# A change to a kernel

A Trainium2 kernel in Tile. Each change is traced through the code before it is run; then its result is given, and at the end why.

## The inputs

From the reference program:

~~~python
D_MODEL = 1024
BATCH = 1
SEQ = 512
DEPTH = 2
N_MIXERS = 3
POOL_WINDOWS = (2, 4, 8, 16)
POOL_GROUPS = len(POOL_WINDOWS)
POOL_GROUP_DIM = D_MODEL // POOL_GROUPS
SGU_CHUNK = 128
SGU_WIDTH = D_MODEL
SGU_HEAD_DIM = 128
SGU_HEADS = SGU_WIDTH // SGU_HEAD_DIM
MLA_HEADS = 16
MLA_Q_LORA = 256
MLA_KV_LORA = 128
MLA_NOPE = 128
MLA_ROPE = 64
MLA_V = 128
ROPE_THETA = 10000.0
Q_BLOCK = 128
D_FF = 4 * D_MODEL
RMS_EPS = 1e-6
LN_EPS = 1e-5
MAX_POS_OFFSET = 4096
N_POOL_LAYERS = len(range(0, DEPTH, N_MIXERS))
N_SGU_LAYERS = len(range(1, DEPTH, N_MIXERS))
N_MLA_LAYERS = len(range(2, DEPTH, N_MIXERS))
kernel_name = 'hybrid_pool_sgu_mla_decoder'
~~~

The reference program's inputs, by name, type and shape:

~~~text
x: float32 [1, 512, 1024]
c: float32 [1, 1024]
positions: int32 [1, 512]
ada_w: float32 [2, 1024, 6144]
ada_b: float32 [2, 6144]
norm_mix_g: float32 [2, 1024]
norm_mlp_g: float32 [2, 1024]
pool_w: float32 [1, 4, 256, 256]
pool_scale: float32 [1, 1024]
sgu_w_in: float32 [1, 1024, 2048]
sgu_ln_g: float32 [1, 1024]
sgu_ln_b: float32 [1, 1024]
sgu_w_s: float32 [1, 8, 128, 128]
sgu_b_s: float32 [1, 8, 128]
sgu_w_out: float32 [1, 1024, 1024]
mla_w_dq_dkv: float32 [0, 1024, 448]
mla_q_norm_g: float32 [0, 256]
mla_kv_norm_g: float32 [0, 128]
mla_w_uq: float32 [0, 256, 3072]
mla_w_ukv: float32 [0, 128, 4096]
mla_w_o: float32 [0, 2048, 1024]
mlp_w1: float32 [2, 1024, 4096]
mlp_w2: float32 [2, 4096, 1024]
final_g: float32 [1024]
~~~

## The kernel

This version passes the check below.

~~~python
from contextlib import ExitStack
import concourse.bass as bass
import concourse.tile as tile
from concourse import mybir
from concourse._compat import with_exitstack
F32 = mybir.dt.float32
F32R = mybir.dt.float32r
AF = mybir.ActivationFunctionType
ALU = mybir.AluOpType
PSUM = bass.MemoryType.PSUM
P = 128
D = 1024
S = 512
KD = D // P
FF = 4096
HEADS = 8
RMS_EPS = 1e-6
LN_EPS = 1e-5
V_C, V_ADAB, V_MIX, V_MLP, V_PS, V_FG, V_N = 0, 8, 104, 120, 136, 144, 152
AHEAD = 2
ADA_PE = 3
@with_exitstack
def decoder_kernel(ctx: ExitStack, tc: tile.TileContext, xT, vecs, ada, pool_w, w1, w2, w_v, w_u, w_o, wsT, lnp, bs, out):
    nc = tc.nc
    V, A, G, T = nc.vector, nc.scalar, nc.gpsimd, nc.tensor
    cp = ctx.enter_context(tc.tile_pool(name="cp", bufs=1))
    raws = ctx.enter_context(tc.tile_pool(name="raws", bufs=6))
    wts = ctx.enter_context(tc.tile_pool(name="wts", bufs=2))
    xs = ctx.enter_context(tc.tile_pool(name="xs", bufs=8))
    hs = ctx.enter_context(tc.tile_pool(name="hs", bufs=8))
    gs = ctx.enter_context(tc.tile_pool(name="gs", bufs=10))
    fs = ctx.enter_context(tc.tile_pool(name="fs", bufs=10))
    sm = ctx.enter_context(tc.tile_pool(name="sm", bufs=2))
    ps = ctx.enter_context(tc.tile_pool(name="ps", bufs=6, space=PSUM))
    ps2 = ctx.enter_context(tc.tile_pool(name="ps2", bufs=1, space=PSUM))
    def f32(t):
        return t.bitcast(F32)
    vec = cp.tile([P, V_N], F32, name="vec")
    nc.sync.dma_start(vec, vecs)
    ones = cp.tile([P, P], F32, name="ones")
    V.memset(ones, 1.0)
    ident = cp.tile([P, P], F32, name="ident")
    G.memset(ident, 0.0)
    G.affine_select(out=ident, in_=ident, compare_op=ALU.not_equal, fill=1.0, base=0, pattern=[[-1, P]], channel_multiplier=1)
    edge = cp.tile([P, 16], F32, name="edge")
    for t in range(16):
        G.memset(edge[:, t : t + 1], 1.0 / (t + 1))
    ca = cp.tile([P, KD], F32, name="ca")
    A.activation(ca, vec[:, V_C : V_C + KD], AF.Silu)
    mods = [cp.tile([P, 48], F32, name=f"mods{i}") for i in range(2)]
    scl = [[cp.tile([P, KD], F32, name=f"scl{i}{n}") for n in range(2)] for i in range(2)]
    x = []
    for k in range(KD):
        xk = xs.tile([P, S], F32, name=f"x{k}", tag="x")
        x.append(xk)
    for k in range(KD):
        nc.sync.dma_start(x[k], xT[:, k, :])
    def load(src, shape=(8, 256)):
        r = raws.tile([P, shape[0], shape[1]], F32, name="raw", tag="raw")
        nc.sync.dma_start(r, src)
        return r
    def split(r, shape=(8, 256)):
        h = wts.tile([P, shape[0], shape[1]], F32R, name="wh", tag="wh")
        l = wts.tile([P, shape[0], shape[1]], F32R, name="wl", tag="wl")
        A.activation(h, r, AF.Copy)
        V.tensor_tensor(l, r, f32(h), ALU.subtract)
        return h, l
    class Block:
        def __init__(self, src, shape=(8, 256)):
            self.src, self.shape, self.raw, self.hl = src, shape, None, None
        def fetch(self):
            if self.raw is None:
                self.raw = load(self.src, self.shape)
        def get(self):
            if self.hl is None:
                self.fetch()
                self.hl = split(self.raw, self.shape)
            return self.hl
    def ada_group(i, cg, npe):
        r = [load(ada[i, cg, :, 4 * h : 4 * h + 4, :], (4, 512)) for h in range(2)]
        w = lambda k: r[k // 4][:, k % 4, :]
        pm = ps2.tile([P, 4], F32, name="pm", tag="pm")
        acc = sm.tile([P, 512], F32, name="acc", tag="acc")
        for k in range(npe, KD):
            if k == npe:
                V.tensor_scalar(acc, w(k), ca[:, k : k + 1], None, ALU.mult)
            else:
                V.scalar_tensor_tensor(acc, w(k), ca[:, k : k + 1], acc, ALU.mult, ALU.add)
        for j in range(4):
            c = slice(P * j, P * j + P)
            for k in range(npe):
                T.matmul(pm[:, j : j + 1], w(k)[:, c], ca[:, k : k + 1], start=(k == 0), stop=False)
            T.matmul(pm[:, j : j + 1], acc[:, c], ones[:, 0:1], start=(npe == 0), stop=True)
        V.tensor_tensor(mods[i][:, 4 * cg : 4 * cg + 4], pm, vec[:, V_ADAB + 48 * i + 4 * cg : V_ADAB + 48 * i + 4 * cg + 4], ALU.add)
        sec = cg // 2
        if cg % 2 == 1 and sec in (1, 4):
            n = sec // 4
            g0 = (V_MIX, V_MLP)[n] + 8 * i
            V.scalar_tensor_tensor(scl[i][n], mods[i][:, 8 * sec : 8 * sec + 8], 1.0, vec[:, g0 : g0 + 8], ALU.add, ALU.mult)
    def mod(i, sec, k):
        return mods[i][:, 8 * sec + k : 8 * sec + k + 1]
    def rms_bcast():
        acc = fs.tile([P, S], F32, name="ssacc", tag="f")
        for k in range(KD):
            if k == 0:
                A.activation(acc, x[k], AF.Square)
            else:
                sq = fs.tile([P, S], F32, name="sq", tag="f")
                A.activation(sq, x[k], AF.Square)
                V.tensor_tensor(acc, acc, sq, ALU.add)
        pss = ps2.tile([P, 4], F32, name="pss", tag="pm")
        for t in range(4):
            T.matmul(pss[:, t : t + 1], acc[:, P * t : P * t + P], ones[:, 0:1], start=True, stop=True)
        r = rsqrt(pss, 1.0 / D, RMS_EPS, 4)
        diag = fs.tile([P, 4, P], F32, name="diag", tag="f")
        V.tensor_tensor(
            diag, ident.unsqueeze(1).to_broadcast([P, 4, P]), r.unsqueeze(2).to_broadcast([P, 4, P]), ALU.mult
        )
        pr = ps2.tile([P, S], F32, name="pr", tag="pr")
        T.matmul(pr, ones, diag.rearrange("p a b -> p (a b)"), start=True, stop=True)
        return pr
    def rsqrt(src, mul, eps, n):
        v = sm.tile([P, n], F32, name="rv", tag=f"rv{n}")
        V.tensor_scalar(v, src, mul, eps, ALU.mult, ALU.add)
        q = sm.tile([P, n], F32, name="rq", tag=f"rq{n}")
        A.activation(q, v, AF.Sqrt)
        r = sm.tile([P, n], F32, name="rr", tag=f"rr{n}")
        V.reciprocal(r, q)
        t = sm.tile([P, n], F32, name="rt", tag=f"rt{n}")
        V.tensor_tensor(t, v, r, ALU.mult)
        V.tensor_tensor(t, t, r, ALU.mult)
        V.tensor_scalar(t, t, -0.5, 1.5, ALU.mult, ALU.add)
        V.tensor_tensor(r, r, t, ALU.mult)
        return r
    def split_act(src, k, bias, pool, tag):
        h = pool.tile([P, S], F32R, name=tag + "h", tag=tag + "h")
        l = pool.tile([P, S], F32R, name=tag + "l", tag=tag + "l")
        if bias is None:
            A.activation(h, src, AF.Copy)
            V.tensor_tensor(l, src, f32(h), ALU.subtract)
        else:
            A.activation(h, src, AF.Identity, bias=bias)
            V.scalar_tensor_tensor(l, src, bias, f32(h), ALU.add, ALU.subtract)
        return h, l
    def norm_split(i, n):
        pr = rms_bcast()
        h = []
        for k in range(KD):
            t = fs.tile([P, S], F32, name="ht", tag="f")
            V.scalar_tensor_tensor(t, x[k], scl[i][n][:, k : k + 1], pr, ALU.mult, ALU.mult)
            h.append(split_act(t, k, mod(i, 3 * n, k), hs, "h"))
        return h
    def mm3(o, w, m, first, last):
        (wh, wl), (mh, ml) = w, m
        T.matmul(o, wl, mh, start=first, stop=False)
        T.matmul(o, wh, ml, start=False, stop=False)
        T.matmul(o, wh, mh, start=False, stop=last)
    def cut(hl, k, c):
        return hl[0][:, k, c], hl[1][:, k, c]
    def residual(k, po, gain):
        V.scalar_tensor_tensor(x[k], po, gain, x[k], ALU.mult, ALU.add)
    for cg in (2, 3, 0, 1):
        ada_group(0, cg, ADA_PE)
    pw = Block(pool_w, (8, 256))
    pw.fetch()
    ada_group(0, 4, ADA_PE)
    ada_group(0, 5, ADA_PE)
    pr = rms_bcast()
    gps = cp.tile([P, KD], F32, name="gps")
    V.tensor_tensor(gps, mods[0][:, 16:24], vec[:, V_PS : V_PS + 8], ALU.mult)
    pwh = pw.get()
    for g in range(4):
        win = 2 << g
        pooled = []
        for ct in range(2):
            k = 2 * g + ct
            t = fs.tile([P, S], F32, name="pt", tag="f")
            V.scalar_tensor_tensor(t, x[k], scl[0][0][:, k : k + 1], pr, ALU.mult, ALU.mult)
            h = fs.tile([P, S], F32, name="ph", tag="f")
            A.activation(h, t, AF.Identity, bias=mod(0, 0, k))
            cur, w = h, 1
            while w < win:
                nx = fs.tile([P, S], F32, name="pn", tag="f")
                V.tensor_tensor(nx[:, w:], cur[:, w:], cur[:, : S - w], ALU.add)
                V.tensor_copy(nx[:, :w], cur[:, :w])
                cur, w = nx, 2 * w
            pd = fs.tile([P, S], F32, name="pd", tag="f")
            V.scalar_tensor_tensor(pd, cur, 1.0 / win, h, ALU.mult, ALU.subtract)
            e = win - 1
            V.tensor_tensor(pd[:, :e], cur[:, :e], edge[:, :e], ALU.mult)
            V.tensor_tensor(pd[:, :e], pd[:, :e], h[:, :e], ALU.subtract)
            pooled.append(split_act(pd, k, None, hs, "h"))
        for m in range(2):
            po = ps.tile([P, S], F32, name="po", tag="mm")
            for ct in range(2):
                mm3(po, cut(pwh, 2 * g + ct, slice(P * m, P * m + P)), pooled[ct], ct == 0, ct == 1)
            residual(2 * g + m, po, gps[:, 2 * g + m : 2 * g + m + 1])
    for cg in (8, 9, 6, 7):
        ada_group(0, cg, ADA_PE)
    def mlp(i, extra):
        seq = [("1", b) for b in range(5)]
        for j in range(4):
            seq += [("2", 4 * j + b) for b in range(4)]
            seq += [("1", b) for b in range(4 * j + 5, min(4 * j + 9, 16))]
        blocks = {}
        for kind, b in seq:
            blocks[kind, b] = Block((w1 if kind == "1" else w2)[i, b])
        extra = list(extra)
        per = -(-len(extra) // (len(seq) - 4)) if extra else 0
        at = 0
        h = norm_split(i, 1)
        g = {}
        def prep(n):
            for q in seq[n : n + AHEAD]:
                blocks[q].get()
        n = 0
        for kind, b in seq:
            prep(n)
            n += 1
            hl = blocks[kind, b].get()
            if kind == "1":
                for s in range(2):
                    f = 2 * b + s
                    po = ps.tile([P, S], F32, name="po", tag="mm")
                    for k in range(KD):
                        mm3(po, cut(hl, k, slice(P * s, P * s + P)), h[k], k == 0, k == KD - 1)
                    r = fs.tile([P, S], F32, name="r", tag="f")
                    A.activation(r, po, AF.Relu)
                    q = fs.tile([P, S], F32, name="q", tag="f")
                    G.tensor_tensor(q, r, r, ALU.mult)
                    g[f] = split_act(q, f, None, gs, "g")
            else:
                j, dp = divmod(b, 4)
                for s in range(2):
                    d = 2 * dp + s
                    po = ps.tile([P, S], F32, name="po", tag="mm")
                    for k in range(KD):
                        mm3(po, cut(hl, k, slice(P * s, P * s + P)), g[8 * j + k], k == 0, k == KD - 1)
                    residual(d, po, mod(i, 5, d))
            for _ in range(per):
                if at < len(extra):
                    extra[at]()
                    at += 1
        while at < len(extra):
            extra[at]()
            at += 1
    ex = [lambda cg=cg: ada_group(0, cg, 0) for cg in (10, 11)]
    ex += [lambda cg=cg: ada_group(1, cg, 0) for cg in (2, 3, 0, 1, 4, 5, 8, 9, 6, 7, 10, 11)]
    mlp(0, ex)
    h = norm_split(1, 0)
    lnt = load(lnp.rearrange("(o a b) -> o a b", o=1, a=2).to_broadcast([P, 2, D]), (2, 1024))
    wb = raws.tile([P, 2, HEADS, P], F32, name="wsbs", tag="raw")
    nc.sync.dma_start(wb[:, 0], wsT)
    nc.sync.dma_start(wb[:, 1], bs.rearrange("(o a b) -> o a b", o=1, a=HEADS).to_broadcast([P, HEADS, P]))
    vt = {}
    for ch in range(2):
        vb = [Block(w_v[ch, kh], (4, 512)) for kh in range(2)]
        po = [ps.tile([P, S], F32, name="po", tag="mm") for _ in range(4)]
        for k in range(KD):
            wh, wl = vb[k // 4].get()
            wk = wh[:, k % 4, :], wl[:, k % 4, :]
            for t in range(4):
                c = slice(P * t, P * t + P)
                mm3(po[t], (h[k][0][:, c], h[k][1][:, c]), wk, k == 0, k == KD - 1)
        for t in range(4):
            v = fs.tile([P, S], F32, name="v", tag="f")
            A.activation(v, po[t], AF.Gelu)
            vt[t, ch] = v
    vn = {}
    for t in range(4):
        st = sm.tile([P, 2, V.BN_STATS_DIM], F32, name="st", tag="st")
        for ch in range(2):
            V.bn_stats(st[:, ch, :], vt[t, ch])
        ag = sm.tile([P, V.BN_AGGR_DIM], F32, name="ag", tag="ag")
        V.bn_aggr(ag, st)
        r = rsqrt(ag[:, 1:2], 1.0, LN_EPS, 1)
        for ch in range(2):
            v = vt[t, ch]
            V.tensor_scalar(v, v, ag[:, 0:1], r, ALU.subtract, ALU.mult)
            V.tensor_tensor(v, v, lnt[:, 0, S * ch : S * ch + S], ALU.mult)
            V.tensor_tensor(v, v, lnt[:, 1, S * ch : S * ch + S], ALU.add)
            vn[t, ch] = split_act(v, 0, None, gs, "g")
    u = []
    ub = [Block(w_u[b]) for b in range(4)]
    for b in range(4):
        for q in ub[b : b + AHEAD]:
            q.get()
        for s in range(2):
            po = ps.tile([P, S], F32, name="po", tag="mm")
            for k in range(KD):
                mm3(po, cut(ub[b].get(), k, slice(P * s, P * s + P)), h[k], k == 0, k == KD - 1)
            t = fs.tile([P, S], F32, name="u", tag="f")
            A.activation(t, po, AF.Gelu)
            u.append(t)
    G.affine_select(
        out=wb[:, 0], in_=wb[:, 0], compare_op=ALU.is_ge, fill=0.0, base=0, pattern=[[0, HEADS], [1, P]], channel_multiplier=-1
    )
    wsh = wts.tile([P, HEADS, P], F32R, name="wsh", tag="wh")
    wsl = wts.tile([P, HEADS, P], F32R, name="wsl", tag="wl")
    A.activation(wsh, wb[:, 0], AF.Copy)
    V.tensor_tensor(wsl, wb[:, 0], f32(wsh), ALU.subtract)
    gt = []
    for hd in range(HEADS):
        po = ps.tile([P, S], F32, name="po", tag="mm")
        ch, c0 = hd // 4, P * (hd % 4)
        for t in range(4):
            vh, vl = vn[t, ch]
            mm3(
                po[:, P * t : P * t + P],
                (vh[:, c0 : c0 + P], vl[:, c0 : c0 + P]),
                (wsh[:, hd, :], wsl[:, hd, :]),
                True,
                True,
            )
        V.tensor_tensor(
            po.rearrange("p (a b) -> p a b", a=4), po.rearrange("p (a b) -> p a b", a=4),
            wb[:, 1, hd, :].unsqueeze(1).to_broadcast([P, 4, P]), ALU.add,
        )
        V.tensor_tensor(u[hd], po, u[hd], ALU.mult)
        gt.append(split_act(u[hd], hd, None, hs, "h"))
    ob = [Block(w_o[b]) for b in range(4)]
    for b in range(4):
        for q in ob[b : b + AHEAD]:
            q.get()
        for s in range(2):
            po = ps.tile([P, S], F32, name="po", tag="mm")
            for k in range(KD):
                mm3(po, cut(ob[b].get(), k, slice(P * s, P * s + P)), gt[k], k == 0, k == KD - 1)
            residual(2 * b + s, po, mod(1, 2, 2 * b + s))
    mlp(1, [])
    pr = rms_bcast()
    for k in range(KD):
        o = fs.tile([P, S], F32, name="o", tag="f")
        V.scalar_tensor_tensor(o, x[k], vec[:, V_FG + k : V_FG + k + 1], pr, ALU.mult, ALU.mult)
        nc.sync.dma_start(out[:, k, :], o)
def _lay_out(inp):
    import numpy as np
    def f(name):
        return np.asarray(inp[name], dtype=np.float32)
    def cols(v):
        return v.reshape(-1, P).T
    def tiles(w, kt, ct):
        return w.reshape(kt, P, -1, ct).transpose(2, 1, 0, 3)
    d = {}
    d["xT"] = f("x")[0].T.reshape(KD, P, S).transpose(1, 0, 2)
    d["vecs"] = np.concatenate(
        [cols(f(n)) for n in ("c", "ada_b", "norm_mix_g", "norm_mlp_g", "pool_scale", "final_g")], axis=1
    )
    d["ada"] = np.stack([tiles(w, KD, 512) for w in f("ada_w")])
    d["pool_w"] = f("pool_w")[0].reshape(8, P, 256).transpose(1, 0, 2)
    d["w1"] = np.stack([tiles(w, KD, 256) for w in f("mlp_w1")])
    d["w2"] = np.stack([w.reshape(4, KD, P, 4, 256).transpose(0, 3, 2, 1, 4).reshape(16, P, KD, 256) for w in f("mlp_w2")])
    win = f("sgu_w_in")[0]
    d["w_v"] = win[:, D:].reshape(2, 4, P, 2, 512).transpose(3, 0, 2, 1, 4)
    d["w_u"] = tiles(win[:, :D], KD, 256)
    d["w_o"] = tiles(f("sgu_w_out")[0], KD, 256)
    d["wsT"] = f("sgu_w_s")[0].transpose(2, 0, 1)
    d["lnp"] = np.concatenate([f("sgu_ln_g")[0], f("sgu_ln_b")[0]])
    d["bs"] = f("sgu_b_s")[0].reshape(-1)
    return {k: np.ascontiguousarray(v) for k, v in d.items()}
def kernel(**inputs):
    import concourse.bacc as _bacc
    from concourse.bass_utils import run_bass_kernel_spmd as _run
    nc = _bacc.Bacc("TRN2", target_bir_lowering=False, num_devices=1)
    arrays, args = {}, []
    for name, a in _lay_out(inputs).items():
        arrays[f"in_{name}"] = a
        args.append(nc.dram_tensor(f"in_{name}", a.shape, mybir.dt.from_np(a.dtype), kind="ExternalInput").ap())
    args.append(nc.dram_tensor("out_0", (P, KD, S), F32, kind="ExternalOutput").ap())
    with tile.TileContext(nc) as tc:
        decoder_kernel(tc, *args)
    r = _run(nc, [arrays], core_ids=[0])
    o = r.results[0]["out_0"]
    return o.transpose(2, 1, 0).reshape(1, S, D)
~~~

## The check

Each version is built for the chip and then run in the instruction-level simulator with its race detector on. The run must end, and the outputs must be finite and agree with the reference within bounds. A version can fail by a data race, a semaphore race, a deadlock, NaN or inf, wrong values, a read of memory that it has not written, or a refusal by the build. The simulator fills memory that was never written with NaN and refuses most reads of bytes that still belong to an earlier tile. Tile gives a tile its slot at its first write; tiles of one tag take their slots in the order in which the code first writes them, while other ready work may be reordered; a deadlock over slots is found when the kernel is built.

## Change 1, to the kernel above

~~~diff
--- before.py
+++ after.py
@@ -12,260 +12,342 @@
 D = 1024
 S = 512
 KD = D // P
-FF = 4096
 HEADS = 8
 RMS_EPS = 1e-6
 LN_EPS = 1e-5
+FULL = ((0, S),)
+HALVES = ((0, S // 2), (S // 2, S))
 V_C, V_ADAB, V_MIX, V_MLP, V_PS, V_FG, V_N = 0, 8, 104, 120, 136, 144, 152
+NB_ADA = 24
+def c_sc(n, k):
+    return 24 * n + 2 * k
+def c_sh(n, k):
+    return 24 * n + 2 * k + 1
+def c_g(n, k):
+    return 24 * n + 16 + k
 AHEAD = 2
-ADA_PE = 3
+N_DVE = 4
 @with_exitstack
-def decoder_kernel(ctx: ExitStack, tc: tile.TileContext, xT, vecs, ada, pool_w, w1, w2, w_v, w_u, w_o, wsT, lnp, bs, out):
+def decoder_kernel(ctx: ExitStack, tc: tile.TileContext, xT, vecs, crow, ada0, ada1, pool_w, w1, w2, w_v, w_u, w_o, wsT, lnp, bs, out):
     nc = tc.nc
     V, A, G, T = nc.vector, nc.scalar, nc.gpsimd, nc.tensor
     cp = ctx.enter_context(tc.tile_pool(name="cp", bufs=1))
-    raws = ctx.enter_context(tc.tile_pool(name="raws", bufs=6))
-    wts = ctx.enter_context(tc.tile_pool(name="wts", bufs=2))
+    raws = ctx.enter_context(tc.tile_pool(name="raws", bufs=5))
+    wts = ctx.enter_context(tc.tile_pool(name="wts", bufs=3))
     xs = ctx.enter_context(tc.tile_pool(name="xs", bufs=8))
     hs = ctx.enter_context(tc.tile_pool(name="hs", bufs=8))
     gs = ctx.enter_context(tc.tile_pool(name="gs", bufs=10))
-    fs = ctx.enter_context(tc.tile_pool(name="fs", bufs=10))
+    fs = ctx.enter_context(tc.tile_pool(name="fs", bufs=9))
     sm = ctx.enter_context(tc.tile_pool(name="sm", bufs=2))
     ps = ctx.enter_context(tc.tile_pool(name="ps", bufs=6, space=PSUM))
-    ps2 = ctx.enter_context(tc.tile_pool(name="ps2", bufs=1, space=PSUM))
+    ps2 = ctx.enter_context(tc.tile_pool(name="ps2", bufs=2, space=PSUM))
     def f32(t):
         return t.bitcast(F32)
+    def ftile(name):
+        return fs.tile([P, S], F32, name=name, tag="f")
+    def bank(name):
+        return ps.tile([P, S], F32, name=name, tag="mm")
+    def bank2(name):
+        return ps2.tile([P, S], F32, name=name, tag="pr")
     vec = cp.tile([P, V_N], F32, name="vec")
     nc.sync.dma_start(vec, vecs)
+    x = [xs.tile([P, S], F32, name=f"x{k}", tag="x") for k in range(KD)]
+    for k in range(KD):
+        nc.sync.dma_start(x[k], xT[:, k, :])
     ones = cp.tile([P, P], F32, name="ones")
     V.memset(ones, 1.0)
     ident = cp.tile([P, P], F32, name="ident")
     G.memset(ident, 0.0)
     G.affine_select(out=ident, in_=ident, compare_op=ALU.not_equal, fill=1.0, base=0, pattern=[[-1, P]], channel_multiplier=1)
+    mhalf = cp.tile([P, 4], F32, name="mhalf")
+    G.memset(mhalf, -0.5)
     edge = cp.tile([P, 16], F32, name="edge")
     for t in range(16):
         G.memset(edge[:, t : t + 1], 1.0 / (t + 1))
+    rows = [cp.tile([P, 256], F32, name=f"row{n}") for n in range(2)]
+    for r in rows:
+        G.memset(r, 0.0)
     ca = cp.tile([P, KD], F32, name="ca")
     A.activation(ca, vec[:, V_C : V_C + KD], AF.Silu)
     mods = [cp.tile([P, 48], F32, name=f"mods{i}") for i in range(2)]
     scl = [[cp.tile([P, KD], F32, name=f"scl{i}{n}") for n in range(2)] for i in range(2)]
-    x = []
-    for k in range(KD):
-        xk = xs.tile([P, S], F32, name=f"x{k}", tag="x")
-        x.append(xk)
-    for k in range(KD):
-        nc.sync.dma_start(x[k], xT[:, k, :])
-    def load(src, shape=(8, 256)):
-        r = raws.tile([P, shape[0], shape[1]], F32, name="raw", tag="raw")
+    def mod(i, c):
+        return mods[i][:, c : c + 1]
+    def load(src, a, b):
+        r = raws.tile([P, a, b], F32, name="raw", tag="raw")
         nc.sync.dma_start(r, src)
         return r
-    def split(r, shape=(8, 256)):
-        h = wts.tile([P, shape[0], shape[1]], F32R, name="wh", tag="wh")
-        l = wts.tile([P, shape[0], shape[1]], F32R, name="wl", tag="wl")
-        A.activation(h, r, AF.Copy)
-        V.tensor_tensor(l, r, f32(h), ALU.subtract)
-        return h, l
     class Block:
-        def __init__(self, src, shape=(8, 256)):
-            self.src, self.shape, self.raw, self.hl = src, shape, None, None
+        def __init__(self, src, a=8, b=256):
+            self.src, self.a, self.b, self.raw, self.hl = src, a, b, None, None
         def fetch(self):
             if self.raw is None:
-                self.raw = load(self.src, self.shape)
+                self.raw = load(self.src, self.a, self.b)
         def get(self):
             if self.hl is None:
                 self.fetch()
-                self.hl = split(self.raw, self.shape)
+                a, b, r = self.a, self.b, self.raw
+                h = wts.tile([P, a, b], F32R, name="wh", tag="wh")
+                l = wts.tile([P, a, b], F32R, name="wl", tag="wl")
+                step = -(-a // 2)
+                for q in range(0, a, step):
+                    c = slice(q, min(q + step, a))
+                    A.activation(h[:, c], r[:, c], AF.Copy)
+                    V.tensor_tensor(l[:, c], r[:, c], f32(h)[:, c], ALU.subtract)
+                self.hl = h, l
             return self.hl
-    def ada_group(i, cg, npe):
-        r = [load(ada[i, cg, :, 4 * h : 4 * h + 4, :], (4, 512)) for h in range(2)]
-        w = lambda k: r[k // 4][:, k % 4, :]
-        pm = ps2.tile([P, 4], F32, name="pm", tag="pm")
-        acc = sm.tile([P, 512], F32, name="acc", tag="acc")
-        for k in range(npe, KD):
-            if k == npe:
-                V.tensor_scalar(acc, w(k), ca[:, k : k + 1], None, ALU.mult)
+    def finish_mods(i, b, pm):
+        V.tensor_tensor(mods[i][:, 2 * b : 2 * b + 2], pm, vec[:, V_ADAB + 48 * i + 2 * b : V_ADAB + 48 * i + 2 * b + 2], ALU.add)
+        n, q = divmod(b, 12)
+        if q < 8:
+            g0 = (V_MIX, V_MLP)[n] + 8 * i + q
+            V.scalar_tensor_tensor(scl[i][n][:, q : q + 1], mod(i, 2 * b), 1.0, vec[:, g0 : g0 + 1], ALU.add, ALU.mult)
+    def ada_pe(b):
+        r = load(ada0[b], KD, 256)
+        acc = sm.tile([P, 256], F32, name="acc", tag="acc")
+        for k in range(N_DVE):
+            if k == 0:
+                V.tensor_scalar(acc, r[:, k], ca[:, k : k + 1], None, ALU.mult)
             else:
-                V.scalar_tensor_tensor(acc, w(k), ca[:, k : k + 1], acc, ALU.mult, ALU.add)
-        for j in range(4):
-            c = slice(P * j, P * j + P)
-            for k in range(npe):
-                T.matmul(pm[:, j : j + 1], w(k)[:, c], ca[:, k : k + 1], start=(k == 0), stop=False)
-            T.matmul(pm[:, j : j + 1], acc[:, c], ones[:, 0:1], start=(npe == 0), stop=True)
-        V.tensor_tensor(mods[i][:, 4 * cg : 4 * cg + 4], pm, vec[:, V_ADAB + 48 * i + 4 * cg : V_ADAB + 48 * i + 4 * cg + 4], ALU.add)
-        sec = cg // 2
-        if cg % 2 == 1 and sec in (1, 4):
-            n = sec // 4
-            g0 = (V_MIX, V_MLP)[n] + 8 * i
-            V.scalar_tensor_tensor(scl[i][n], mods[i][:, 8 * sec : 8 * sec + 8], 1.0, vec[:, g0 : g0 + 8], ALU.add, ALU.mult)
-    def mod(i, sec, k):
-        return mods[i][:, 8 * sec + k : 8 * sec + k + 1]
-    def rms_bcast():
-        acc = fs.tile([P, S], F32, name="ssacc", tag="f")
-        for k in range(KD):
-            if k == 0:
-                A.activation(acc, x[k], AF.Square)
-            else:
-                sq = fs.tile([P, S], F32, name="sq", tag="f")
-                A.activation(sq, x[k], AF.Square)
-                V.tensor_tensor(acc, acc, sq, ALU.add)
-        pss = ps2.tile([P, 4], F32, name="pss", tag="pm")
-        for t in range(4):
-            T.matmul(pss[:, t : t + 1], acc[:, P * t : P * t + P], ones[:, 0:1], start=True, stop=True)
-        r = rsqrt(pss, 1.0 / D, RMS_EPS, 4)
-        diag = fs.tile([P, 4, P], F32, name="diag", tag="f")
-        V.tensor_tensor(
-            diag, ident.unsqueeze(1).to_broadcast([P, 4, P]), r.unsqueeze(2).to_broadcast([P, 4, P]), ALU.mult
-        )
-        pr = ps2.tile([P, S], F32, name="pr", tag="pr")
-        T.matmul(pr, ones, diag.rearrange("p a b -> p (a b)"), start=True, stop=True)
-        return pr
+                V.scalar_tensor_tensor(acc, r[:, k], ca[:, k : k + 1], acc, ALU.mult, ALU.add)
+        pr = bank2("prow")
+        for k in range(N_DVE, KD):
+            T.matmul(pr[0:1, 0:256], ca[:, k : k + 1], r[:, k], start=(k == N_DVE), stop=False)
+        T.matmul(pr[0:1, 0:256], ones[:, 0:1], acc, start=(N_DVE == KD), stop=True)
+        row = rows[b % 2]
+        A.activation(row[0:1, :], pr[0:1, 0:256], AF.Copy)
+        pm = pr[:, 256:258]
+        for j in range(2):
+            T.matmul(pm[:, j : j + 1], row[:, P * j : P * j + P], ones[:, 0:1], start=True, stop=True)
+        finish_mods(0, b, pm)
+    cb = cp.tile([P, D], F32, name="cb")
+    def ada_dve(i, src, b):
+        r = load(src, 2, D)
+        pm = sm.tile([P, 2], F32, name="pmv", tag="pmv")
+        for j in range(2):
+            V.scalar_tensor_tensor(r[:, j], r[:, j], 1.0, cb, ALU.mult, ALU.mult, accum_out=pm[:, j : j + 1])
+        finish_mods(i, b, pm)
+    class Norm:
+        def __init__(self):
+            self.acc = ftile("ssacc")
+            self.new = {}
+        def add(self, k, lo, hi, eng=None):
+            if lo not in self.new:
+                self.new[lo] = 1
+                A.activation(self.acc[:, lo:hi], x[k][:, lo:hi], AF.Square)
+                return
+            sq = ftile("sq")
+            A.activation(sq[:, lo:hi], x[k][:, lo:hi], AF.Square)
+            (eng or V).tensor_tensor(self.acc[:, lo:hi], self.acc[:, lo:hi], sq[:, lo:hi], ALU.add)
+        def bcast(self, lo, hi):
+            n = (hi - lo) // P
+            pr = bank2("pr")
+            for t in range(n):
+                T.matmul(pr[:, t : t + 1], self.acc[:, lo + P * t : lo + P * t + P], ones[:, 0:1], start=True, stop=True)
+            r = rsqrt(pr[:, 0:n], 1.0 / D, RMS_EPS, n)
+            diag = ftile("diag")
+            V.tensor_tensor(
+                diag[:, lo:hi].rearrange("p (a b) -> p a b", a=n),
+                ident.unsqueeze(1).to_broadcast([P, n, P]),
+                r.unsqueeze(2).to_broadcast([P, n, P]),
+                ALU.mult,
+            )
+            T.matmul(pr[:, lo:hi], ones, diag[:, lo:hi], start=True, stop=True)
+            return pr
     def rsqrt(src, mul, eps, n):
         v = sm.tile([P, n], F32, name="rv", tag=f"rv{n}")
         V.tensor_scalar(v, src, mul, eps, ALU.mult, ALU.add)
-        q = sm.tile([P, n], F32, name="rq", tag=f"rq{n}")
-        A.activation(q, v, AF.Sqrt)
         r = sm.tile([P, n], F32, name="rr", tag=f"rr{n}")
-        V.reciprocal(r, q)
+        G.tensor_tensor(r, v, mhalf[:, 0:n], ALU.pow)
         t = sm.tile([P, n], F32, name="rt", tag=f"rt{n}")
         V.tensor_tensor(t, v, r, ALU.mult)
         V.tensor_tensor(t, t, r, ALU.mult)
         V.tensor_scalar(t, t, -0.5, 1.5, ALU.mult, ALU.add)
         V.tensor_tensor(r, r, t, ALU.mult)
         return r
-    def split_act(src, k, bias, pool, tag):
-        h = pool.tile([P, S], F32R, name=tag + "h", tag=tag + "h")
-        l = pool.tile([P, S], F32R, name=tag + "l", tag=tag + "l")
-        if bias is None:
-            A.activation(h, src, AF.Copy)
-            V.tensor_tensor(l, src, f32(h), ALU.subtract)
-        else:
-            A.activation(h, src, AF.Identity, bias=bias)
-            V.scalar_tensor_tensor(l, src, bias, f32(h), ALU.add, ALU.subtract)
-        return h, l
-    def norm_split(i, n):
-        pr = rms_bcast()
-        h = []
-        for k in range(KD):
-            t = fs.tile([P, S], F32, name="ht", tag="f")
-            V.scalar_tensor_tensor(t, x[k], scl[i][n][:, k : k + 1], pr, ALU.mult, ALU.mult)
-            h.append(split_act(t, k, mod(i, 3 * n, k), hs, "h"))
-        return h
+    def pair(pool, tag):
+        return tuple(pool.tile([P, S], F32R, name=tag + q, tag=tag + q) for q in "hl")
+    def norm_tile(i, n, k, pr, hl, lo, hi):
+        h, l = hl
+        c = slice(lo, hi)
+        t = ftile("ht")
+        V.scalar_tensor_tensor(t[:, c], x[k][:, c], scl[i][n][:, k : k + 1], pr[:, c], ALU.mult, ALU.mult)
+        A.activation(h[:, c], t[:, c], AF.Identity, bias=mod(i, c_sh(n, k)))
+        V.scalar_tensor_tensor(l[:, c], t[:, c], mod(i, c_sh(n, k)), f32(h)[:, c], ALU.add, ALU.subtract)
+    def split_act(src, hl):
+        h, l = hl
+        A.activation(h, src, AF.Copy)
+        V.tensor_tensor(l, src, f32(h), ALU.subtract)
+        return hl
     def mm3(o, w, m, first, last):
         (wh, wl), (mh, ml) = w, m
         T.matmul(o, wl, mh, start=first, stop=False)
         T.matmul(o, wh, ml, start=False, stop=False)
         T.matmul(o, wh, mh, start=False, stop=last)
-    def cut(hl, k, c):
-        return hl[0][:, k, c], hl[1][:, k, c]
-    def residual(k, po, gain):
-        V.scalar_tensor_tensor(x[k], po, gain, x[k], ALU.mult, ALU.add)
-    for cg in (2, 3, 0, 1):
-        ada_group(0, cg, ADA_PE)
-    pw = Block(pool_w, (8, 256))
+    def cut(hl, *ix):
+        return hl[0][ix], hl[1][ix]
+    def residual(k, po, gain, lo=0, hi=S):
+        V.scalar_tensor_tensor(x[k][:, lo:hi], po[:, lo:hi], gain, x[k][:, lo:hi], ALU.mult, ALU.add)
+    ALL = slice(None)
+    def wcol(hl, k, s):
+        return cut(hl, ALL, k, slice(P * s, P * s + P))
+    def tok(hl, lo, hi):
+        return cut(hl, ALL, slice(lo, hi))
+    nrm = Norm()
+    for k in range(KD):
+        nrm.add(k, 0, S)
+    pr = nrm.bcast(0, S)
+    pw = Block(pool_w)
+    gps = cp.tile([P, KD], F32, name="gps")
+    b0 = cp.tile([P, KD], F32, name="b0")
+    q = []
+    for k in range(KD):
+        win = 2 << (k // 2)
+        xr = ftile("xr")
+        V.tensor_tensor(xr, x[k], pr, ALU.mult)
+        cur, w = xr, 1
+        while w < win:
+            nx = ftile("pn")
+            V.tensor_tensor(nx[:, w:], cur[:, w:], cur[:, : S - w], ALU.add)
+            A.activation(nx[:, :w], cur[:, :w], AF.Copy)
+            cur, w = nx, 2 * w
+        qk = gs.tile([P, S], F32, name="q", tag="gh")
+        V.scalar_tensor_tensor(qk, cur, 1.0 / win, xr, ALU.mult, ALU.subtract)
+        e = win - 1
+        V.tensor_tensor(qk[:, :e], cur[:, :e], edge[:, :e], ALU.mult)
+        V.tensor_tensor(qk[:, :e], qk[:, :e], xr[:, :e], ALU.subtract)
+        q.append(qk)
+    for b in range(4):
+        ada_pe(b)
     pw.fetch()
-    ada_group(0, 4, ADA_PE)
-    ada_group(0, 5, ADA_PE)
-    pr = rms_bcast()
-    gps = cp.tile([P, KD], F32, name="gps")
-    V.tensor_tensor(gps, mods[0][:, 16:24], vec[:, V_PS : V_PS + 8], ALU.mult)
+    for b in range(4, 12):
+        ada_pe(b)
     pwh = pw.get()
+    pooled = []
+    for k in range(KD):
+        win = 2 << (k // 2)
+        sh = mod(0, c_sh(0, k))
+        V.tensor_scalar(b0[:, k : k + 1], sh, float(win), 1.0 / win, ALU.mult, ALU.mult)
+        V.tensor_tensor(b0[:, k : k + 1], b0[:, k : k + 1], sh, ALU.subtract)
+        pd = ftile("pd")
+        A.activation(pd, q[k], AF.Identity, bias=b0[:, k : k + 1], scale=scl[0][0][:, k : k + 1])
+        pooled.append(split_act(pd, pair(hs, "h")))
+    V.tensor_tensor(gps, mods[0][:, c_g(0, 0) : c_g(0, 0) + 8], vec[:, V_PS : V_PS + 8], ALU.mult)
+    nrm = Norm()
     for g in range(4):
-        win = 2 << g
-        pooled = []
-        for ct in range(2):
-            k = 2 * g + ct
-            t = fs.tile([P, S], F32, name="pt", tag="f")
-            V.scalar_tensor_tensor(t, x[k], scl[0][0][:, k : k + 1], pr, ALU.mult, ALU.mult)
-            h = fs.tile([P, S], F32, name="ph", tag="f")
-            A.activation(h, t, AF.Identity, bias=mod(0, 0, k))
-            cur, w = h, 1
-            while w < win:
-                nx = fs.tile([P, S], F32, name="pn", tag="f")
-                V.tensor_tensor(nx[:, w:], cur[:, w:], cur[:, : S - w], ALU.add)
-                V.tensor_copy(nx[:, :w], cur[:, :w])
-                cur, w = nx, 2 * w
-            pd = fs.tile([P, S], F32, name="pd", tag="f")
-            V.scalar_tensor_tensor(pd, cur, 1.0 / win, h, ALU.mult, ALU.subtract)
-            e = win - 1
-            V.tensor_tensor(pd[:, :e], cur[:, :e], edge[:, :e], ALU.mult)
-            V.tensor_tensor(pd[:, :e], pd[:, :e], h[:, :e], ALU.subtract)
-            pooled.append(split_act(pd, k, None, hs, "h"))
         for m in range(2):
-            po = ps.tile([P, S], F32, name="po", tag="mm")
+            d = 2 * g + m
+            po = bank("po")
             for ct in range(2):
-                mm3(po, cut(pwh, 2 * g + ct, slice(P * m, P * m + P)), pooled[ct], ct == 0, ct == 1)
-            residual(2 * g + m, po, gps[:, 2 * g + m : 2 * g + m + 1])
-    for cg in (8, 9, 6, 7):
-        ada_group(0, cg, ADA_PE)
-    def mlp(i, extra):
-        seq = [("1", b) for b in range(5)]
+                mm3(po, wcol(pwh, 2 * g + ct, m), pooled[2 * g + ct], ct == 0, ct == 1)
+            residual(d, po, gps[:, d : d + 1])
+            nrm.add(d, 0, S)
+    def mlp(i, start, extra, final):
+        g = {}
+        def evac(f, po):
+            r = ftile("r")
+            A.activation(r, po, AF.Relu)
+            q = ftile("q")
+            A.activation(q, r, AF.Square)
+            h, l = pair(gs, "g")
+            A.activation(h, r, AF.Square)
+            V.tensor_tensor(l, q, f32(h), ALU.subtract)
+            g[f] = h, l
+        done, h = start(evac)
+        seq = [("1", b) for b in range(done, 5)]
         for j in range(4):
             seq += [("2", 4 * j + b) for b in range(4)]
             seq += [("1", b) for b in range(4 * j + 5, min(4 * j + 9, 16))]
-        blocks = {}
-        for kind, b in seq:
-            blocks[kind, b] = Block((w1 if kind == "1" else w2)[i, b])
+        blocks = {(kd, b): Block((w1 if kd == "1" else w2)[i, b]) for kd, b in seq}
         extra = list(extra)
-        per = -(-len(extra) // (len(seq) - 4)) if extra else 0
+        due = len(extra) / (len(seq) - 6)
         at = 0
-        h = norm_split(i, 1)
-        g = {}
-        def prep(n):
-            for q in seq[n : n + AHEAD]:
-                blocks[q].get()
-        n = 0
-        for kind, b in seq:
-            prep(n)
-            n += 1
-            hl = blocks[kind, b].get()
+        def m2(j, d, po, lo, hi):
+            hl = blocks["2", 4 * j + d // 2].get()
+            for k in range(KD):
+                mm3(po[:, lo:hi], wcol(hl, k, d % 2), tok(g[8 * j + k], lo, hi), k == 0, k == KD - 1)
+            residual(d, po, mod(i, c_g(1, d)), lo, hi)
+        for n, (kind, b) in enumerate(seq):
+            for qb in seq[n : n + 1 + AHEAD]:
+                blocks[qb].get()
+            while at < len(extra) and at < due * n:
+                extra[at]()
+                at += 1
             if kind == "1":
                 for s in range(2):
-                    f = 2 * b + s
-                    po = ps.tile([P, S], F32, name="po", tag="mm")
+                    po = bank("po")
+                    hl = blocks[kind, b].get()
                     for k in range(KD):
-                        mm3(po, cut(hl, k, slice(P * s, P * s + P)), h[k], k == 0, k == KD - 1)
-                    r = fs.tile([P, S], F32, name="r", tag="f")
-                    A.activation(r, po, AF.Relu)
-                    q = fs.tile([P, S], F32, name="q", tag="f")
-                    G.tensor_tensor(q, r, r, ALU.mult)
-                    g[f] = split_act(q, f, None, gs, "g")
-            else:
-                j, dp = divmod(b, 4)
+                        mm3(po, wcol(hl, k, s), h[k], k == 0, k == KD - 1)
+                    evac(2 * b + s, po)
+            elif b < 14:
                 for s in range(2):
-                    d = 2 * dp + s
-                    po = ps.tile([P, S], F32, name="po", tag="mm")
-                    for k in range(KD):
-                        mm3(po, cut(hl, k, slice(P * s, P * s + P)), g[8 * j + k], k == 0, k == KD - 1)
-                    residual(d, po, mod(i, 5, d))
-            for _ in range(per):
-                if at < len(extra):
-                    extra[at]()
-                    at += 1
-        while at < len(extra):
-            extra[at]()
-            at += 1
-    ex = [lambda cg=cg: ada_group(0, cg, 0) for cg in (10, 11)]
-    ex += [lambda cg=cg: ada_group(1, cg, 0) for cg in (2, 3, 0, 1, 4, 5, 8, 9, 6, 7, 10, 11)]
-    mlp(0, ex)
-    h = norm_split(1, 0)
-    lnt = load(lnp.rearrange("(o a b) -> o a b", o=1, a=2).to_broadcast([P, 2, D]), (2, 1024))
+                    d = 2 * (b % 4) + s
+                    m2(b // 4, d, bank("po"), 0, S)
+                    if b >= 12:
+                        for lo, hi in HALVES:
+                            final(d, lo, hi)
+            elif b == 14:
+                pos = {d: bank("po") for d in range(4, 8)}
+                for lo, hi in HALVES:
+                    for d in range(4, 8):
+                        m2(3, d, pos[d], lo, hi)
+                        final(d, lo, hi)
+    def start0(evac):
+        h = [pair(hs, "h") for _ in range(KD)]
+        wk = []
+        w13 = w1[0, 0:3].rearrange("b p k c -> p b (k c)")
+        pos = [bank("po") for _ in range(6)]
+        pr = nrm.bcast(0, S)
+        for k in range(KD):
+            ada_pe(12 + k)
+            if k % 2 == 0:
+                wk.append(Block(w13[:, :, 256 * k : 256 * k + 512], 3, 512))
+            wk[k // 2].get()
+            norm_tile(0, 1, k, pr, h[k], 0, S)
+            hl = wk[k // 2].get()
+            for f in range(6):
+                c0 = 256 * (k % 2) + P * (f % 2)
+                mm3(pos[f], cut(hl, ALL, f // 2, slice(c0, c0 + P)), h[k], k == 0, k == KD - 1)
+        for f in range(6):
+            evac(f, pos[f])
+        return 3, h
+    def cb_load():
+        nc.sync.dma_start(cb, crow.rearrange("(o a) -> o a", o=1).to_broadcast([P, D]))
+        A.activation(cb, cb, AF.Silu)
+    ex = [cb_load]
+    ex += [lambda b=b: ada_dve(0, ada1[0, b - 20], b) for b in range(20, 24)]
+    ex += [lambda b=b: ada_dve(1, ada1[1 + b // 4, b % 4], b) for b in range(24)]
+    nrm1 = Norm()
+    mlp(0, start0, ex, nrm1.add)
+    lnt = load(lnp.rearrange("(o a b) -> o a b", o=1, a=2).to_broadcast([P, 2, D]), 2, D)
+    h = [pair(hs, "h") for _ in range(KD)]
+    vt = {}
+    pos = {}
+    for ch in range(2):
+        vb = [Block(w_v[ch, kh], 4, 512) for kh in range(2)]
+        for hf, (lo, hi) in enumerate(HALVES):
+            if ch == 0:
+                pr = nrm1.bcast(lo, hi)
+            ts = (2 * hf, 2 * hf + 1)
+            for t in ts:
+                pos[t] = bank("po")
+            for k in range(KD):
+                if ch == 0:
+                    norm_tile(1, 0, k, pr, h[k], lo, hi)
+                wk = cut(vb[k // 4].get(), ALL, k % 4)
+                for t in ts:
+                    mm3(pos[t], tok(h[k], P * t, P * t + P), wk, k == 0, k == KD - 1)
+            for t in ts:
+                v = ftile("v")
+                A.activation(v, pos[t], AF.Gelu)
+                vt[t, ch] = v
     wb = raws.tile([P, 2, HEADS, P], F32, name="wsbs", tag="raw")
     nc.sync.dma_start(wb[:, 0], wsT)
     nc.sync.dma_start(wb[:, 1], bs.rearrange("(o a b) -> o a b", o=1, a=HEADS).to_broadcast([P, HEADS, P]))
-    vt = {}
-    for ch in range(2):
-        vb = [Block(w_v[ch, kh], (4, 512)) for kh in range(2)]
-        po = [ps.tile([P, S], F32, name="po", tag="mm") for _ in range(4)]
-        for k in range(KD):
-            wh, wl = vb[k // 4].get()
-            wk = wh[:, k % 4, :], wl[:, k % 4, :]
-            for t in range(4):
-                c = slice(P * t, P * t + P)
-                mm3(po[t], (h[k][0][:, c], h[k][1][:, c]), wk, k == 0, k == KD - 1)
-        for t in range(4):
-            v = fs.tile([P, S], F32, name="v", tag="f")
-            A.activation(v, po[t], AF.Gelu)
-            vt[t, ch] = v
+    G.affine_select(
+        out=wb[:, 0], in_=wb[:, 0], compare_op=ALU.is_ge, fill=0.0, base=0, pattern=[[0, HEADS], [1, P]], channel_multiplier=-1
+    )
     vn = {}
     for t in range(4):
         st = sm.tile([P, 2, V.BN_STATS_DIM], F32, name="st", tag="st")
@@ -279,60 +361,81 @@
             V.tensor_scalar(v, v, ag[:, 0:1], r, ALU.subtract, ALU.mult)
             V.tensor_tensor(v, v, lnt[:, 0, S * ch : S * ch + S], ALU.mult)
             V.tensor_tensor(v, v, lnt[:, 1, S * ch : S * ch + S], ALU.add)
-            vn[t, ch] = split_act(v, 0, None, gs, "g")
-    u = []
+            vn[t, ch] = split_act(v, pair(gs, "g"))
+    ws = [split_act(wb[:, 0, 4 * c : 4 * c + 4, :].rearrange("p a b -> p (a b)"), pair(gs, "g")) for c in range(2)]
+    u = {}
+    gt = {}
     ub = [Block(w_u[b]) for b in range(4)]
-    for b in range(4):
-        for q in ub[b : b + AHEAD]:
-            q.get()
-        for s in range(2):
-            po = ps.tile([P, S], F32, name="po", tag="mm")
-            for k in range(KD):
-                mm3(po, cut(ub[b].get(), k, slice(P * s, P * s + P)), h[k], k == 0, k == KD - 1)
-            t = fs.tile([P, S], F32, name="u", tag="f")
-            A.activation(t, po, AF.Gelu)
-            u.append(t)
-    G.affine_select(
-        out=wb[:, 0], in_=wb[:, 0], compare_op=ALU.is_ge, fill=0.0, base=0, pattern=[[0, HEADS], [1, P]], channel_multiplier=-1
-    )
-    wsh = wts.tile([P, HEADS, P], F32R, name="wsh", tag="wh")
-    wsl = wts.tile([P, HEADS, P], F32R, name="wsl", tag="wl")
-    A.activation(wsh, wb[:, 0], AF.Copy)
-    V.tensor_tensor(wsl, wb[:, 0], f32(wsh), ALU.subtract)
-    gt = []
-    for hd in range(HEADS):
-        po = ps.tile([P, S], F32, name="po", tag="mm")
+    def do_u(n):
+        for qb in ub[n // 2 : n // 2 + 1 + AHEAD]:
+            qb.get()
+        po = bank("po")
+        for k in range(KD):
+            mm3(po, wcol(ub[n // 2].get(), k, n % 2), h[k], k == 0, k == KD - 1)
+        u[n] = ftile("u")
+        A.activation(u[n], po, AF.Gelu)
+    def do_mix(hd):
+        po = bank("po")
         ch, c0 = hd // 4, P * (hd % 4)
         for t in range(4):
-            vh, vl = vn[t, ch]
-            mm3(
-                po[:, P * t : P * t + P],
-                (vh[:, c0 : c0 + P], vl[:, c0 : c0 + P]),
-                (wsh[:, hd, :], wsl[:, hd, :]),
-                True,
-                True,
-            )
+            mm3(po[:, P * t : P * t + P], tok(vn[t, ch], c0, c0 + P), tok(ws[ch], c0, c0 + P), True, True)
         V.tensor_tensor(
-            po.rearrange("p (a b) -> p a b", a=4), po.rearrange("p (a b) -> p a b", a=4),
-            wb[:, 1, hd, :].unsqueeze(1).to_broadcast([P, 4, P]), ALU.add,
+            po.rearrange("p (a b) -> p a b", a=4),
+            po.rearrange("p (a b) -> p a b", a=4),
+            wb[:, 1, hd, :].unsqueeze(1).to_broadcast([P, 4, P]),
+            ALU.add,
         )
         V.tensor_tensor(u[hd], po, u[hd], ALU.mult)
-        gt.append(split_act(u[hd], hd, None, hs, "h"))
+    for op in "u0 u1 u2 u3 m0 u4 m1 m2 u5 m3 m4 u6 m5 u7 m6 m7".split():
+        (do_u if op[0] == "u" else do_mix)(int(op[1]))
+    for hd in range(HEADS):
+        gt[hd] = split_act(u[hd], pair(hs, "h"))
+    nrm2 = Norm()
     ob = [Block(w_o[b]) for b in range(4)]
-    for b in range(4):
-        for q in ob[b : b + AHEAD]:
-            q.get()
-        for s in range(2):
-            po = ps.tile([P, S], F32, name="po", tag="mm")
+    def do_o(d, po, lo, hi):
+        for qb in ob[d // 2 : d // 2 + 1 + AHEAD]:
+            qb.get()
+        for k in range(KD):
+            mm3(po[:, lo:hi], wcol(ob[d // 2].get(), k, d % 2), tok(gt[k], lo, hi), k == 0, k == KD - 1)
+        residual(d, po, mod(1, c_g(0, d)), lo, hi)
+    for d in range(4):
+        do_o(d, bank("po"), 0, S)
+        for lo, hi in HALVES:
+            nrm2.add(d, lo, hi)
+    po4 = {d: bank("po") for d in range(4, 8)}
+    for lo, hi in HALVES:
+        for d in range(4, 8):
+            do_o(d, po4[d], lo, hi)
+            nrm2.add(d, lo, hi)
+    def start1(evac):
+        h = [pair(hs, "h") for _ in range(KD)]
+        wb = [Block(w1[1, b]) for b in range(2)]
+        pos = [bank("po") for _ in range(4)]
+        for lo, hi in HALVES:
+            pr = nrm2.bcast(lo, hi)
             for k in range(KD):
-                mm3(po, cut(ob[b].get(), k, slice(P * s, P * s + P)), gt[k], k == 0, k == KD - 1)
-            residual(2 * b + s, po, mod(1, 2, 2 * b + s))
-    mlp(1, [])
-    pr = rms_bcast()
-    for k in range(KD):
-        o = fs.tile([P, S], F32, name="o", tag="f")
-        V.scalar_tensor_tensor(o, x[k], vec[:, V_FG + k : V_FG + k + 1], pr, ALU.mult, ALU.mult)
-        nc.sync.dma_start(out[:, k, :], o)
+                norm_tile(1, 1, k, pr, h[k], lo, hi)
+                for f in range(4):
+                    mm3(pos[f][:, lo:hi], wcol(wb[f // 2].get(), k, f % 2), tok(h[k], lo, hi), k == 0, k == KD - 1)
+        for f in range(4):
+            evac(f, pos[f])
+        return 2, h
+    nrm3 = Norm()
+    mlp(1, start1, [], nrm3.add)
+    for lo, hi in HALVES:
+        pr = nrm3.bcast(lo, hi)
+        for k in range(KD):
+            o = ftile("o")
+            V.scalar_tensor_tensor(o[:, lo:hi], x[k][:, lo:hi], vec[:, V_FG + k : V_FG + k + 1], pr[:, lo:hi], ALU.mult, ALU.mult)
+            nc.sync.dma_start(out[:, k, lo:hi], o[:, lo:hi])
+def _ada_columns():
+    tiles = []
+    for n in range(2):
+        sh, sc, g = (8 * (3 * n + m) for m in range(3))
+        for k in range(KD):
+            tiles += [sc + k, sh + k]
+        tiles += [g + k for k in range(KD)]
+    return tiles
 def _lay_out(inp):
     import numpy as np
     def f(name):
@@ -341,12 +444,18 @@
         return v.reshape(-1, P).T
     def tiles(w, kt, ct):
         return w.reshape(kt, P, -1, ct).transpose(2, 1, 0, 3)
+    order = _ada_columns()
     d = {}
     d["xT"] = f("x")[0].T.reshape(KD, P, S).transpose(1, 0, 2)
+    adab = f("ada_b").reshape(2, 48, P)[:, order]
     d["vecs"] = np.concatenate(
-        [cols(f(n)) for n in ("c", "ada_b", "norm_mix_g", "norm_mlp_g", "pool_scale", "final_g")], axis=1
+        [cols(v) for v in (f("c"), adab, f("norm_mix_g"), f("norm_mlp_g"), f("pool_scale"), f("final_g"))], axis=1
     )
-    d["ada"] = np.stack([tiles(w, KD, 512) for w in f("ada_w")])
+    d["crow"] = f("c")[0]
+    aw = f("ada_w").reshape(2, D, 48, P)[:, :, order]
+    d["ada0"] = aw[0, :, :40].reshape(KD, P, 20, 256).transpose(2, 1, 0, 3)
+    rest = np.concatenate([aw[0, :, 40:], aw[1]], axis=1)
+    d["ada1"] = rest.reshape(D, 7, 4, 2, P).transpose(1, 2, 4, 3, 0)
     d["pool_w"] = f("pool_w")[0].reshape(8, P, 256).transpose(1, 0, 2)
     d["w1"] = np.stack([tiles(w, KD, 256) for w in f("mlp_w1")])
     d["w2"] = np.stack([w.reshape(4, KD, P, 4, 256).transpose(0, 3, 2, 1, 4).reshape(16, P, KD, 256) for w in f("mlp_w2")])
~~~

### Trace

1. The diff in order.
- Constants: FF and ADA_PE go; FULL (unused), HALVES, NB_ADA, N_DVE and the column maps `c_sc/c_sh/c_g` arrive.
- Pools: raws 6→5, wts 2→3, fs 10→9, ps2 1→2 with the single tag "pr"; new cp tiles mhalf, rows, cb, b0.
- `Block.get` splits in two parts.
- `ada_group` becomes `ada_pe` (row product, turned through PE) and `ada_dve` (accum_out).
- `rms_bcast` becomes `Norm`, by halves; `rsqrt` uses Pool `ALU.pow`.
- Pooling runs before modulation, with q in gs tag "gh".
- `mlp` takes start, extra and final; start0 and start1 hold 6 and 4 banks.
- SGU is reordered, with ws in gs; the output goes by halves.
- Host layout: reordered ada columns, crow, ada0, ada1.

2. Space, padded to 32 B. cp: 608+512+512+32+64+2048+32+384+128+4096+32+32 = 8480. raws 40960, wts 49152, xs 16384, hs 32768, gs 40960, fs 18432. sm is 2×(1024+32+288+64+32) = 2880. The total is 210016 against about 212,800 (about 208 KiB), so about 2,800 bytes remain. PSUM is 6+2 = 8 banks, exactly all of them.

3. Host columns. `tiles += [sc + k, sh + k]`, then the gains, give 24 columns per n, matching `c_sc`, `c_sh`, `c_g`. For b=13, `divmod(13, 12)` is (1, 1) and column 26 = c_sc(1,1), so `scl[i][1][:, 1]` gets the right scale. `ada0` is (20,P,8,256). `rest` has 56 tiles in (7,4,P,2,D); `ada1[1 + b // 4, b % 4]` starts at tile 8+2b, the layer-1 pair. The argument order follows the dict. Layout agrees.

4. ada_pe. The group writes `pr[0:1, 0:256]` with start at k=4 and stop at acc. ACT copies row 0 into `row[0:1, :]`; the other 127 partitions hold zero from `G.memset(r, 0.0)`. The product with ones then returns row[0, m] on partition m. Does the start of the pm matmuls, in the same bank, damage the first group? That group is complete and already read, because row feeds the second matmul; the Trainium skill's PSUM page says start clears bits, not data. Column 257's start likewise leaves column 256's data. Rows alternate, and Tile tracks their reuse.

5. Tag "pr" in start0: `pr = nrm.bcast(0, S)` lives until norm_tile k=7 while `ada_pe(12 + k)` makes eight more tiles in two slots. Does prow 13 wait for pr's slot, which would be circular? Slots come from a free pool, so prow 13 takes the slot freed by prow 12's finish_mods read. Neither finish_mods nor the row copy needs a later norm_tile. No cycle.

6. Norm halves. For lo=0 the stats sit in columns 0:2 and the broadcast overwrites 0:256, but diag depends on the rsqrt read of those stats. For lo=256 the regions are disjoint. Only `diag[:, lo:hi]` is written and read, and `pr[:, c]` is read only there. `self.new` is keyed by lo, so each half of acc is first written by Square. All acc halves precede their bcast.

7. rsqrt: pow is on Pool with v, mhalf and r in SBUF; PSUM is read only by the VectorE tensor_scalar. v is positive, so v to the power -0.5 is finite. The Trainium skill does not say whether Pool accepts this pow; no printed line opposes it.

8. Pooling. xr = x·pr; q = window mean − xr. The shift cancels, both inside and on the edge, and `b0` = sh·win/win − sh is 0. pd = q·scl + b0 equals the old value. The trees write `nx[:, w:]` and `nx[:, :w]`, covering 512 columns. Eight q tiles fit 10 gh slots; fs holds three at a time.

9. Weights. At k=0, `w13[:, :, 0:512]` covers k 0 and 1; f=3, k=1 uses block 1, c0=384, which is k=1, s=1. At k=7 wk[3] is used with c0 up to 384. Four Blocks over three slots: wk[3] waits for wk[0], last read at k=1. `step` for a=3 is 2, giving 0:2 and 2:3. In the main loop `seq[n : n + 1 + AHEAD]` needs three slots; n+2 takes that of n−1, already issued. At b=14 blocks 14 and 15 stay for both halves; b=15 does nothing, and d=4..7 cover both.

10. Extras: seq has 29 entries and due = 29/23 = 1.26. n=0 runs none. n=1 runs cb_load and b=20. n=2 (first "2", d=0,1) needs columns 40, 41 from b=20: present. n=3 needs b=21, run at n=2; n=4 needs b=22, run at n=3; n=5 needs b=23, run at n=4. By n=23 all 29 have run, before n=28, so mods[1] is complete for SGU. In `ada_dve`, r, cb and pm are SBUF and both accum columns are written before finish_mods. That accum_out sums is how the call reads; its lowering is not printed.

11. Open groups by half. start1 finishes lo=0 over all k before the start at columns 256:512 of the same bank, so the cleared bits belong to a finished group. The same holds at b=14 and po4. start0 uses six separate banks; its extra work uses ps2 only.

12. SGU slots. Eight v tiles fill fs to 8 of 9; during ch 0 the peak is acc, four v and a few temporaries. vn takes 8 gs pairs and ws 2, exactly 10, after mlp(0)'s g is done. The vn splits free the v tiles before eight u tiles. gt is split after m7, when h has been read by u7, so hs's eight pairs turn over in code order. start1's h waits for gt, whose last read is in do_o d=7, earlier on PE. raws holds lnt and wb plus transients within 5. m0 through m7 each follow their u in the list.

13. evac: h rounds Square(r) and l = q − h, with both matmul operands F32R from ACT and VectorE. Residual slices have one PSUM input. The final output writes each half before its DMA.

14. Nothing found is a fault. The riskiest access is the long-lived pr beside eight prow tiles; the finish_mods reads freeing the other slot close it. Remaining doubt lies in Pool pow, accum_out and about 2,800 bytes of space. The forecast is that the version passes.

Verdict before the run: it passes the check (chance of passing: 77 in 100).

### Result

The version passed the check.

## Why change 1 passed

A near version deadlocked:

~~~text
DeadlockException: Deadlock detected!
Tile acc_859 (needed by I-860, InstTensorScalarPtr from kernel.py::110) is waiting for a slot of tag 'acc' (without tag= or offset=, a tile's tag is its name) of pool 'sm' (bufs=2); all of that tag's slots are held by acc_769, acc_810.
Tile prow_774 (needed by I-775, InstMatmult from kernel.py::115) is waiting for a slot of tag 'mm' of pool 'ps' (bufs=6); all of that tag's slots are held by po_694, po_695, po_696, po_697, po_698, po_699.
[cut]
~~~

From that version to this one:

~~~diff
--- before.py
+++ after.py
@@ -111,5 +111,5 @@
             else:
                 V.scalar_tensor_tensor(acc, r[:, k], ca[:, k : k + 1], acc, ALU.mult, ALU.add)
-        pr = bank("prow")
+        pr = bank2("prow")
         for k in range(N_DVE, KD):
             T.matmul(pr[0:1, 0:256], ca[:, k : k + 1], r[:, k], start=(k == N_DVE), stop=False)
@@ -117,8 +117,8 @@
         row = rows[b % 2]
         A.activation(row[0:1, :], pr[0:1, 0:256], AF.Copy)
-        pm = bank("pm")
+        pm = pr[:, 256:258]
         for j in range(2):
             T.matmul(pm[:, j : j + 1], row[:, P * j : P * j + P], ones[:, 0:1], start=True, stop=True)
-        finish_mods(0, b, pm[:, 0:2])
+        finish_mods(0, b, pm)
     cb = cp.tile([P, D], F32, name="cb")
     def ada_dve(i, src, b):
@@ -142,8 +142,8 @@
         def bcast(self, lo, hi):
             n = (hi - lo) // P
-            pss = bank2("pss")
+            pr = bank2("pr")
             for t in range(n):
-                T.matmul(pss[:, t : t + 1], self.acc[:, lo + P * t : lo + P * t + P], ones[:, 0:1], start=True, stop=True)
-            r = rsqrt(pss[:, 0:n], 1.0 / D, RMS_EPS, n)
+                T.matmul(pr[:, t : t + 1], self.acc[:, lo + P * t : lo + P * t + P], ones[:, 0:1], start=True, stop=True)
+            r = rsqrt(pr[:, 0:n], 1.0 / D, RMS_EPS, n)
             diag = ftile("diag")
             V.tensor_tensor(
@@ -153,5 +153,4 @@
                 ALU.mult,
             )
-            pr = bank2("prb")
             T.matmul(pr[:, lo:hi], ones, diag[:, lo:hi], start=True, stop=True)
             return pr
@@ -296,6 +295,4 @@
                         final(d, lo, hi)
     def start0(evac):
-        pr = None
-        ab = 12
         h = [pair(hs, "h") for _ in range(KD)]
         wk = []
@@ -322,5 +319,4 @@
     ex += [lambda b=b: ada_dve(0, ada1[0, b - 20], b) for b in range(20, 24)]
     ex += [lambda b=b: ada_dve(1, ada1[1 + b // 4, b % 4], b) for b in range(24)]
-    nrm = Norm() if False else nrm
     nrm1 = Norm()
     mlp(0, start0, ex, nrm1.add)
~~~

It could most easily have broken in `start0`. There `pos = [bank("po") for _ in range(6)]` takes all six slots of tag 'mm' at k=0 and frees them only at `evac(f, pos[f])`, after k=7. Between, `ada_pe(12 + k)` must make the scale and shift that `norm_tile(0, 1, k, ...)` reads before that k's matmuls. The line that keeps it right is `pr = bank2("prow")`, with `pm = pr[:, 256:258]` in the same tile. The row products cycle through the ps2 slot that the long-lived `pr` does not hold, and `finish_mods` frees each one without needing any po.

The near version had `bank("prow")` and `bank("pm")`. Its message shows prow_774 waiting for tag 'mm' with po_694 to po_699 holding all six slots. Those accumulators need later k, later k needs the modulation, and the modulation needs prow: a cycle. acc_859 waits behind acc_769 and acc_810, likely the accumulators of stalled `ada_pe` calls. prow_774 is likely that of `ada_pe(13)`, since `ada_pe(12)` comes before the first po write.

The deciding rule comes from the code and the message: when every slot of a tag is held until work that itself needs a slot of that tag, none of them frees.

The trace in hindsight. The forecast was right. Step 5 decided it: `pr` keeps one ps2 slot and successive prow tiles turn over in the other, freed by `finish_mods`. Step 11 adds "its extra work uses ps2 only", the point on which the near version failed. No step that the verdict rests on is found false. Step 12 overstates the ch 0 peak: acc is last read by `nrm1.bcast` for the second half, before that half's two v tiles can be written, so acc is never live beside four v tiles; the count still fits. The sums recount: 210016 bytes with about 2,800 left, 29 entries and 29 extras, last extra at n=23. Step 7 rested on an unprinted rule for Pool `ALU.pow`, and step 10 on the unprinted lowering of `accum_out`. The pass settles both for the build and simulator, and the space; on the chip they are not run.

To carry over. When work is moved inside a loop that holds every PSUM slot of a tag until its end, check that each tile the loop's later trips depend on draws from another tag, and that a slot there can free without those trips.
